# Hybrid layer: windowed attention, gated recurrence, squared-ReLU MLP, embedding gate

A Trainium2 kernel in Tile, and a series of changes to it. Each change is traced through the code, then its result is given.

The kernel computes one layer for 512 tokens and 1024 channels on one core, with activations held transposed as eight [128, 512] chunks. Weights come as units of [128, 1024]: `wsplit` loads each through the two-slot `wr` tag, ScalarE writes the high F32R half into `wh`, VectorE writes the remainder into `wl`, and `wload` keeps three units ahead of the one in use. Every `proj` call sums three F32R products per chunk in one PSUM bank of the four-slot `mm` tag, while transposes and norm sums use the two-slot `tr` tag. `rms_bcast` multiplies sums of squares by `ones` on TensorE to spread them over all partitions. Reads and writes are ordered by the tracked dependencies on each tile, and a tag's slot passes on when the last reader of its tile has finished.

## The inputs

The reference program's inputs, by name, type and shape:

~~~text
x: float32 [1, 512, 1024]
p: float32 [1, 1, 512, 256]
g_mix: float32 [1, 1024]
w_in: float32 [1, 1024, 5632]
conv_w: float32 [1, 4, 1024]
conv_b: float32 [1, 1024]
w_rg: float32 [1, 16, 64, 64]
b_rg: float32 [1, 1024]
w_ig: float32 [1, 16, 64, 64]
b_ig: float32 [1, 1024]
lru_lambda: float32 [1, 1024]
w_rnn_proj: float32 [1, 1024, 1024]
q_gain: float32 [1, 64]
k_gain: float32 [1, 64]
sinks: float32 [1, 16]
w_attn_proj: float32 [1, 1024, 1024]
w_out: float32 [1, 1024, 1024]
g_mlp: float32 [1, 1024]
w_up: float32 [1, 1024, 4096]
w_down: float32 [1, 4096, 1024]
g_ple: float32 [1, 1024]
w_ple_gate: float32 [1, 1024, 1024]
w_ple_proj: float32 [1, 256, 1024]
~~~

## The kernel

This version passes the check below.

~~~python
from contextlib import ExitStack
from functools import partial
import concourse.bass as bass
import concourse.tile as tile
from concourse import mybir
from concourse.masks import make_identity
from concourse._compat import with_exitstack
F32 = mybir.dt.float32
F32R = mybir.dt.float32r
AF = mybir.ActivationFunctionType
ALU = mybir.AluOpType
AX = mybir.AxisListType
PSUM = bass.MemoryType.PSUM
P = 128
S = 512
D = 1024
KC = D // P
HD = 64
NB = S // P
EPS = 1e-6
NEG = -3.0e38
U_QKV = 0
U_X = 12
U_GATE = 20
U_GB = 21
U_GA = 29
U_ATT = 37
U_G = 45
U_RNN = 53
U_OUT = 61
U_MLP = 69
U_PLE = 133
U_PG = 135
N_UNITS = 143
V_GMIX, V_GMLP, V_GPLE, V_CB, V_BRG, V_BIG, V_LAM, V_CW = 0, 8, 16, 24, 32, 40, 48, 56
N_VEC = 56 + 4 * 8
AHEAD = 3
F_BUFS = 24
W_BUFS = 4
N_WARM = 18
CUT = 6
LAG = 2
def weight_order():
    def run(u, n=KC):
        return list(range(u, u + n))
    o = run(U_QKV, 12) + run(U_GB) + run(U_GA)
    for m in range(KC + LAG):
        if m < KC:
            o.append(U_X + m)
        if m >= LAG:
            o.append(U_ATT + m - LAG)
    o += run(U_G) + run(U_RNN) + run(U_OUT) + run(U_MLP, 64) + run(U_PLE, 2) + run(U_PG)
    assert sorted(o + run(U_GATE, 1)) == list(range(N_UNITS))
    return o
@with_exitstack
def layer_kernel(ctx, tc, w_all, x_t, p_t, vecs, row, ctab, out_t):
    nc = tc.nc
    const = ctx.enter_context(tc.tile_pool(name="const", bufs=1))
    wp = ctx.enter_context(tc.tile_pool(name="wp", bufs=2))
    act = ctx.enter_context(tc.tile_pool(name="act", bufs=1))
    ps = ctx.enter_context(tc.tile_pool(name="ps", bufs=1, space=PSUM))
    E = mybir.EngineType
    ctx.enter_context(tc.manual_schedule(engines={E.PE, E.Activation, E.SP, E.Pool}))
    def rtile(name):
        return act.tile([P, 4, 2, S], F32R, tag="r", name=name, bufs=4)
    def rtiles(name):
        return [rtile(f"{name}{i}") for i in range(2)]
    def chunk(tiles, k):
        return tiles[k // 4][:, k % 4]
    def ftile(name):
        return act.tile([P, S], F32, tag="f", name=name, bufs=F_BUFS)
    def mm_ps(name):
        return ps.tile([P, S], F32, tag="mm", name=name, bufs=4)
    def tr_ps(name):
        return ps.tile([P, S], F32, tag="tr", name=name, bufs=2)
    order = weight_order()
    ready = {}
    def wissue(parts=1):
        u = order.pop(0)
        ready[u] = wsplit(u, wp, W_BUFS, parts)
    def wsplit(u, pool, bufs, parts=1):
        raw = wp.tile([P, 1024], F32, tag="wr", name=f"wr{u}", bufs=2)
        wh = pool.tile([P, 1024], F32R, tag="wh", name=f"wh{u}", bufs=bufs)
        wl = pool.tile([P, 1024], F32R, tag="wl", name=f"wl{u}", bufs=bufs)
        n = 1024 // parts
        cuts = [slice(i * n, (i + 1) * n) for i in range(parts)]
        for c in cuts:
            nc.sync.dma_start(raw[:, c], w_all[u][:, c])
        for c in cuts:
            nc.scalar.activation(wh[:, c], raw[:, c], AF.Copy)
            nc.vector.tensor_tensor(out=wl[:, c], in0=raw[:, c], in1=wh[:, c].bitcast(F32),
                                    op=ALU.subtract)
        return wh, wl
    def wload(u):
        while u not in ready or (order and len(ready) <= AHEAD):
            wissue()
        return ready.pop(u)
    def split(src, r):
        nc.scalar.activation(r[:, 0, :], src, AF.Copy)
        nc.vector.tensor_tensor(
            out=r[:, 1, :], in0=src, in1=r[:, 0, :].bitcast(F32), op=ALU.subtract
        )
    def split_scaled(src, scale, r):
        nc.scalar.activation(r[:, 0, :], src, AF.Copy, scale=scale)
        nc.vector.scalar_tensor_tensor(
            out=r[:, 1, :], in0=src, scalar=scale, in1=r[:, 0, :].bitcast(F32),
            op0=ALU.mult, op1=ALU.subtract,
        )
    def mm3(out, ah, al, bh, bl, start, stop):
        nc.tensor.matmul(out, ah, bh, start=start, stop=False)
        nc.tensor.matmul(out, ah, bl, start=False, stop=False)
        nc.tensor.matmul(out, al, bh, start=False, stop=stop)
    def proj(out, w, acts, ks=range(KC), kcs=KC, w0=0, t=slice(0, S)):
        wh, wl = w
        for k in ks:
            c = slice(w0 + k * P, w0 + (k + 1) * P)
            a = chunk(acts, k)
            mm3(out, wh[:, c], wl[:, c], a[:, 0, t], a[:, 1, t], k == 0, k == kcs - 1)
    vec = const.tile([P, N_VEC], F32, name="vec")
    nc.scalar.dma_start(vec, vecs)
    tab = const.tile([P, 768], F32, name="tab")
    rowb = const.tile([P, 144], F32, name="rowb")
    sinkb, qg, kg = rowb[:, 0:16], rowb[:, 16:80], rowb[:, 80:144]
    cosv = tab[:, 0:128].rearrange("p (n d) -> p n d", d=32)
    sinv = tab[:, 128:256].rearrange("p (n d) -> p n d", d=32)
    neg, after = tab[:, 256:384], tab[:, 384:512]
    keep = tab[:, 512:640], tab[:, 640:768]
    ident = const.tile([P, P], F32, name="ident")
    make_identity(nc, ident)
    ones = const.tile([P, P], F32, name="ones")
    nc.gpsimd.memset(ones, 1.0)
    mhalf = const.tile([P, 16], F32, name="mhalf")
    nc.gpsimd.memset(mhalf, -0.5)
    def col(v, m):
        return vec[:, v + m : v + m + 1]
    def rms_bcast(sqacc, name):
        pb = tr_ps(f"pb_{name}")
        nc.tensor.matmul(pb, ones, sqacc, start=True, stop=True)
        ms = ftile(f"ms_{name}")
        nc.vector.tensor_scalar(out=ms, in0=pb, scalar1=1.0 / D, scalar2=EPS,
                                op0=ALU.mult, op1=ALU.add)
        y = act.tile([P, S], F32, tag="rb", name=f"rb_{name}", bufs=1)
        nc.scalar.activation(y, ms, AF.Abs_reciprocal_sqrt)
        t = ftile(f"nt_{name}")
        nc.vector.tensor_tensor(out=t, in0=y, in1=y, op=ALU.mult)
        nc.vector.tensor_tensor(out=t, in0=t, in1=ms, op=ALU.mult)
        nc.vector.tensor_scalar(out=t, in0=t, scalar1=-0.5, scalar2=1.5,
                                op0=ALU.mult, op1=ALU.add)
        nc.vector.tensor_tensor(out=y, in0=y, in1=t, op=ALU.mult)
        return y
    def warm_up():
        pw = tr_ps("pw")
        for _ in range(N_WARM):
            nc.tensor.matmul(pw[:, 0:P], ident, ident, start=True, stop=True)
    def sq_accumulate(src, acc, first, name):
        t = acc if first else ftile(f"sq_{name}")
        nc.scalar.activation(t, src, AF.Square)
        if not first:
            nc.gpsimd.tensor_tensor(out=acc, in0=acc, in1=t, op=ALU.add)
    xg = rtiles("xg")
    sqx = ftile("sqx")
    warm_up()
    xs = []
    for k in range(KC):
        xs.append(ftile(f"x{k}"))
        nc.sync.dma_start(xs[k], x_t[k * P : (k + 1) * P, :])
        split_scaled(xs[k], col(V_GMIX, k), chunk(xg, k))
        if k % 2 == 0 and k < 6:
            wissue(2 if k == 0 else 1)
    for k in range(KC):
        sq_accumulate(xs[k], sqx, k == 0, f"x{k}")
    nc.sync.dma_start(rowb, row.broadcast_to([P, 144]))
    nc.sync.dma_start(tab, ctab)
    att_scope = ExitStack()
    att = att_scope.enter_context(tc.tile_pool(name="att", bufs=1))
    kt = [att.tile([P, 4, S], F32R, name=f"kt{i}") for i in range(2)]
    vt = att.tile([P, NB, 256], F32, name="vt")
    def qkv_group(grp, name, after=()):
        banks = [mm_ps(f"{name}{n}") for n in range(NB)]
        for kp in range(4):
            wh, wl = wload(U_QKV + grp * 4 + kp)
            for kk in range(2):
                k = 2 * kp + kk
                c = slice(kk * S, (kk + 1) * S)
                a = chunk(xg, k)
                for n in range(NB):
                    t = slice(n * P, (n + 1) * P)
                    mm3(banks[n], a[:, 0, t], a[:, 1, t], wh[:, c], wl[:, c],
                        k == 0, k == KC - 1)
            if kp < len(after):
                after[kp]()
        return banks
    msx = const.tile([P, NB], F32, name="msx")
    rtok = const.tile([P, NB], F32, name="rtok")
    e64 = const.tile([P, NB], F32, name="e64")
    def token_stats():
        ptk = tr_ps("ptk")
        for n in range(NB):
            nc.tensor.matmul(ptk[:, 2 * n : 2 * n + 2], sqx[:, n * P : (n + 1) * P],
                             ones[:, 0:2], start=True, stop=True)
        nc.vector.tensor_scalar(
            out=msx, in0=ptk[:, 0 : 2 * NB].rearrange("p (n t) -> p n t", t=2)[:, :, 0],
            scalar1=1.0 / D, scalar2=EPS, op0=ALU.mult, op1=ALU.add)
        nc.vector.tensor_scalar(out=e64, in0=msx, scalar1=HD * EPS, scalar2=None, op0=ALU.mult)
        nc.gpsimd.tensor_tensor(out=rtok, in0=msx, in1=mhalf[:, 0:NB], op=ALU.pow)
    def rope_tables(gain, mul, name):
        cc = const.tile([P, NB, HD], F32, name=f"cc_{name}")
        ss = const.tile([P, NB, HD], F32, name=f"ss_{name}")
        g1 = gain[:, 0:32].unsqueeze(1).broadcast_to([P, NB, 32])
        g2 = gain[:, 32:64].unsqueeze(1).broadcast_to([P, NB, 32])
        tt = nc.gpsimd.tensor_tensor
        tt(out=cc[:, :, 0:32], in0=cosv, in1=g1, op=ALU.mult)
        tt(out=cc[:, :, 32:64], in0=cosv, in1=g2, op=ALU.mult)
        tt(out=ss[:, :, 0:32], in0=sinv, in1=g2, op=ALU.mult)
        tt(out=ss[:, :, 32:64], in0=sinv, in1=g1, op=ALU.mult)
        ts = nc.gpsimd.tensor_scalar
        ts(out=ss[:, :, 0:32], in0=ss[:, :, 0:32], scalar1=-mul, scalar2=1.0,
           op0=ALU.mult, op1=ALU.mult)
        if mul != 1.0:
            ts(out=ss[:, :, 32:64], in0=ss[:, :, 32:64], scalar1=mul, scalar2=1.0,
               op0=ALU.mult, op1=ALU.mult)
            ts(out=cc, in0=cc, scalar1=mul, scalar2=1.0, op0=ALU.mult, op1=ALU.mult)
        return cc, ss
    def big(name):
        return att.tile([P, 4, 256], F32, tag="sm", name=name, bufs=2)
    def k_side(banks):
        kraw = big("kraw")
        for n in range(NB):
            nc.scalar.activation(kraw[:, n, :], banks[n][:, 0:256], AF.Copy)
            nc.vector.tensor_copy(vt[:, n, :], banks[n][:, 256:512])
        return kraw
    def k_scale(kraw):
        kn = big("kn")
        nc.scalar.activation(kn, kraw, AF.Square)
        sc = att.tile([P, NB, 4], F32, name="sck")
        nc.vector.tensor_reduce(out=sc, in_=kn.rearrange("p n (h d) -> p n h d", d=HD),
                                axis=AX.X, op=ALU.add)
        nc.vector.tensor_tensor(out=sc, in0=sc, in1=e64.unsqueeze(2).broadcast_to([P, NB, 4]),
                                op=ALU.add)
        nc.gpsimd.tensor_tensor(out=sc, in0=sc,
                                in1=mhalf.rearrange("p (n h) -> p n h", h=4), op=ALU.pow)
        for n in range(NB):
            nc.gpsimd.tensor_scalar(out=vt[:, n, :], in0=vt[:, n, :],
                                    scalar1=rtok[:, n : n + 1], scalar2=1.0,
                                    op0=ALU.mult, op1=ALU.mult)
        return kn, sc
    def k_rope(kraw, kn, sc):
        def heads(t):
            return t.rearrange("p n (h d) -> p n h d", d=HD)
        def bc(t, lo, hi):
            return t[:, :, lo:hi].unsqueeze(2).broadcast_to([P, NB, 4, hi - lo])
        tt = nc.vector.tensor_tensor
        tt(out=heads(kn), in0=heads(kraw), in1=sc.unsqueeze(3).broadcast_to([P, NB, 4, HD]),
           op=ALU.mult)
        tt(out=heads(kraw), in0=heads(kn), in1=bc(cck, 0, HD), op=ALU.mult)
        for lo, hi in ((0, 32), (32, 64)):
            b = ftile(f"kb{lo}").rearrange("p (n h d) -> p n h d", h=4, d=32)
            src = heads(kn)[:, :, :, 32 - lo : 64 - lo]
            dst = heads(kraw)[:, :, :, lo:hi]
            tt(out=b, in0=src, in1=bc(ssk, lo, hi), op=ALU.mult)
            tt(out=dst, in0=dst, in1=b, op=ALU.add)
    k2s = {}
    def k_split(kraw, n):
        k2 = att.tile([P, 2, 4, 2, HD], F32R, tag="qs", name=f"k2_{n}", bufs=2)
        krb = kraw[:, n, :].rearrange("p (h d) -> p h d", d=HD).unsqueeze(2).broadcast_to(
            [P, 4, 2, HD])
        nc.scalar.activation(k2[:, 0], krb, AF.Copy)
        nc.vector.tensor_tensor(out=k2[:, 1], in0=krb, in1=k2[:, 0].bitcast(F32),
                                op=ALU.subtract)
        k2s[n] = k2
    def k_transpose(n):
        k2 = k2s.pop(n)
        for i in range(2):
            pt = tr_ps(f"pkt{n}_{i}")
            for h in range(4):
                nc.tensor.transpose(
                    pt[:, h * P : (h + 1) * P],
                    k2[:, i, h].bitcast(F32).rearrange("p a d -> p (a d)"), ident)
            nc.vector.tensor_copy(kt[i][:, :, n * P : (n + 1) * P],
                                  pt.rearrange("p (h t) -> p h t", t=P))
    q_raw, q_sc, q_rot, q_t = {}, {}, {}, {}
    def q_evac(j, banks):
        for n in range(NB):
            raw = ftile(f"q{j}{n}")
            if n % 2 == 0:
                nc.scalar.activation(raw, banks[n], AF.Copy)
            else:
                nc.vector.tensor_copy(raw, banks[n])
            q_raw[4 * j + n] = raw
    def q_scale(u):
        n = u % NB
        sq = ftile(f"asq_{u}")
        nc.scalar.activation(sq, q_raw[u], AF.Square)
        sc = att.tile([P, 8], F32, tag="sc", name=f"sc_{u}", bufs=4)
        nc.vector.tensor_reduce(out=sc, in_=sq.rearrange("p (h d) -> p h d", d=HD),
                                axis=AX.X, op=ALU.add)
        nc.vector.tensor_scalar(out=sc, in0=sc, scalar1=e64[:, n : n + 1],
                                scalar2=None, op0=ALU.add)
        nc.gpsimd.tensor_tensor(out=sc, in0=sc, in1=mhalf[:, 0:8], op=ALU.pow)
        q_sc[u] = sc
    def q_rope(u):
        n = u % NB
        src = q_raw.pop(u).rearrange("p (h d) -> p h d", d=HD)
        a = ftile(f"ra_{u}").rearrange("p (h d) -> p h d", d=HD)
        b = ftile(f"rb_{u}").rearrange("p (h d) -> p h d", d=HD)
        tt = nc.vector.tensor_tensor
        def tb(t, lo, hi):
            return t[:, n, lo:hi].unsqueeze(1).broadcast_to([P, 8, hi - lo])
        tt(out=a, in0=src, in1=tb(ccq, 0, HD), op=ALU.mult)
        tt(out=b[:, :, 0:32], in0=src[:, :, 32:64], in1=tb(ssq, 0, 32), op=ALU.mult)
        tt(out=b[:, :, 32:64], in0=src[:, :, 0:32], in1=tb(ssq, 32, 64), op=ALU.mult)
        tt(out=a, in0=a, in1=b, op=ALU.add)
        q2 = att.tile([P, 8, 2, HD], F32R, tag="qs", name=f"q2_{u}", bufs=2)
        nc.scalar.activation(q2[:, :, 0, :], a, AF.Copy)
        q_rot[u] = a, q2
    def q_low(u):
        a, q2 = q_rot[u]
        nc.vector.tensor_tensor(out=q2[:, :, 1, :], in0=a, in1=q2[:, :, 0, :].bitcast(F32),
                                op=ALU.subtract)
    def q_transpose(u):
        _, q2 = q_rot.pop(u)
        for g in range(2):
            pt = tr_ps(f"pqt{u}{g}")
            for i in range(4):
                nc.tensor.transpose(
                    pt[:, i * P : (i + 1) * P],
                    q2[:, 4 * g + i].bitcast(F32).rearrange("p a d -> p (a d)"), ident)
            qt = att.tile([P, 4, P], F32R, tag="qt", name=f"qt{u}{g}", bufs=4)
            nc.scalar.activation(qt, pt.rearrange("p (h t) -> p h t", t=P), AF.Copy)
            q_t[u, g] = qt
    def window(u):
        n = u % NB
        return max(n - 1, 0), (2 if n else 1)
    probs, p_t_ = {}, {}
    def scores(u, g):
        kv = 2 * (u // NB) + g
        b0, nb = window(u)
        pss = ps.tile([P, 4, 256], F32, tag="S", name=f"S{u}{g}", bufs=1)
        for i in range(4):
            for part in range(2):
                nc.tensor.matmul(pss[:, i, :], q_t[u, g][:, i, :],
                                 kt[part][:, kv, b0 * P : b0 * P + 256],
                                 start=part == 0, stop=part == 1)
        return pss
    def heads4(m):
        return m.unsqueeze(1).broadcast_to([P, 4, P])
    def softmax_max(u, g, pss):
        kv = 2 * (u // NB) + g
        sm = big(f"sm{u}{g}").rearrange("p a b -> p (a b)")[:, 0 : 4 * P]
        sm = sm.rearrange("p (i c) -> p i c", c=P)
        if u % NB:
            nc.scalar.activation(sm, pss[:, :, P : 2 * P], AF.Copy)
            nc.vector.copy_predicated(sm, heads4(after.bitcast(mybir.dt.int32)), pss[:, :, 0:P])
        else:
            nc.vector.tensor_tensor(out=sm, in0=pss[:, :, 0:P], in1=heads4(neg), op=ALU.add)
        st = att.tile([P, 4, 4], F32, tag="st", name=f"st{u}{g}", bufs=4)
        m, ngm = st[:, 0], st[:, 1]
        scg = q_sc[u][:, 4 * g : 4 * g + 4]
        sk = sinkb[:, 4 * kv : 4 * kv + 4]
        nc.vector.tensor_reduce(out=m, in_=sm, axis=AX.X, op=ALU.max)
        nc.vector.tensor_tensor(out=m, in0=m, in1=scg, op=ALU.mult)
        nc.vector.tensor_tensor(out=m, in0=m, in1=sk, op=ALU.max)
        nc.vector.tensor_scalar(out=ngm, in0=m, scalar1=-1.0, scalar2=None, op0=ALU.mult)
        nc.vector.tensor_tensor(out=st[:, 3], in0=sk, in1=m, op=ALU.subtract)
        probs[u, g] = sm, st
    def softmax_exp(u, g):
        sm, st = probs[u, g]
        for i in range(4):
            nc.scalar.activation(sm[:, i, :], sm[:, i, :], AF.Exp, bias=st[:, 1, i : i + 1],
                                 scale=q_sc[u][:, 4 * g + i : 4 * g + i + 1],
                                 accum_out=st[:, 2, i : i + 1])
        nc.scalar.activation(st[:, 3], st[:, 3], AF.Exp)
    def softmax_norm(u, g):
        sm, st = probs[u, g]
        den = st[:, 2]
        nc.vector.tensor_tensor(out=den, in0=den, in1=st[:, 3], op=ALU.add)
        nc.vector.reciprocal(den, den)
        for i in range(4):
            nc.gpsimd.tensor_scalar(out=sm[:, i, :], in0=sm[:, i, :],
                                    scalar1=den[:, i : i + 1], scalar2=1.0,
                                    op0=ALU.mult, op1=ALU.mult)
    def p_transpose(u, g):
        sm, _ = probs[u, g]
        pt = tr_ps(f"ppt{u}{g}")
        for i in range(4):
            nc.tensor.transpose(pt[:, i * P : (i + 1) * P], sm[:, i, :], ident)
        p_t_[u, g] = pt
    def p_evac(u, g):
        pt = p_t_.pop((u, g))
        n = window(u)[1]
        for kb in range(n):
            prt = ftile(f"pt{u}{g}{kb}")
            if n == 1:
                nc.scalar.activation(prt, pt, AF.Copy)
            else:
                nc.vector.tensor_tensor(out=prt.rearrange("p (i t) -> p i t", t=P),
                                        in0=pt.rearrange("p (i t) -> p i t", t=P),
                                        in1=heads4(keep[kb]), op=ALU.mult)
            p_t_[u, g, kb] = prt
    def pv(u):
        po = mm_ps(f"po{u}")
        b0, nb = window(u)
        for kb in range(nb):
            for g in range(2):
                kv = 2 * (u // NB) + g
                nc.tensor.matmul(po[g * HD : (g + 1) * HD, :],
                                 vt[:, b0 + kb, kv * HD : (kv + 1) * HD],
                                 p_t_.pop((u, g, kb)), start=kb == 0, stop=kb == nb - 1)
        return po.rearrange("p (i t) -> p i t", t=P)
    def o_split(u, po):
        t = slice(u % NB * P, (u % NB + 1) * P)
        oj = o[u // NB]
        nc.scalar.activation(oj[:, :, 0, t], po, AF.Copy)
        nc.vector.tensor_tensor(out=oj[:, :, 1, t], in0=po, in1=oj[:, :, 0, t].bitcast(F32),
                                op=ALU.subtract)
    kv_banks = qkv_group(0, "pkv")
    kraw = k_side(kv_banks)
    ccq, ssq = rope_tables(qg, 1.0, "q")
    cck, ssk = rope_tables(kg, 8.0, "k")
    norm = {}
    def first_stats():
        token_stats()
        norm["k"] = k_scale(kraw)
        norm["x"] = rms_bcast(sqx, "x")
    lam = vec[:, V_LAM : V_LAM + 8]
    sp = const.tile([P, 8, 6], F32, name="sp")
    e_, s_, s2, pl, rl, c4 = (sp[:, :, i] for i in range(6))
    nc.scalar.activation(e_, lam, AF.Abs)
    nc.scalar.activation(e_, e_, AF.Exp, scale=-1.0)
    nc.vector.tensor_scalar(out=s_, in0=e_, scalar1=2.0, scalar2=None, op0=ALU.add)
    nc.vector.reciprocal(s_, s_)
    nc.vector.tensor_tensor(out=s_, in0=s_, in1=e_, op=ALU.mult)
    nc.vector.tensor_tensor(out=s2, in0=s_, in1=s_, op=ALU.mult)
    nc.vector.tensor_scalar(out=pl, in0=s2, scalar1=1.0 / 17, scalar2=None, op0=ALU.mult)
    for d in (15, 13, 11, 9, 7, 5, 3):
        nc.vector.scalar_tensor_tensor(out=pl, in0=pl, scalar=1.0 / d, in1=s2,
                                       op0=ALU.add, op1=ALU.mult)
    nc.vector.scalar_tensor_tensor(out=pl, in0=pl, scalar=1.0, in1=s_,
                                   op0=ALU.add, op1=ALU.mult)
    nc.vector.tensor_scalar(out=rl, in0=lam, scalar1=-1.0, scalar2=0.0,
                            op0=ALU.mult, op1=ALU.max)
    nc.vector.tensor_scalar(out=rl, in0=rl, scalar1=4.0, scalar2=None, op0=ALU.mult)
    cs = const.tile([P, 2, 8], F32, name="cs")
    nc.vector.scalar_tensor_tensor(out=cs[:, 0, :], in0=pl, scalar=8.0, in1=rl,
                                   op0=ALU.mult, op1=ALU.add)
    nc.vector.tensor_scalar(out=cs[:, 1, :], in0=cs[:, 0, :], scalar1=-2.0, scalar2=None,
                            op0=ALU.mult)
    q_banks = qkv_group(1, "pq0", [
        first_stats,
        lambda: k_rope(kraw, *norm["k"]),
        lambda: (k_split(kraw, 0), k_split(kraw, 1)),
    ])
    q_evac(0, q_banks)
    def q_first():
        q_scale(0)
        q_rope(0)
        q_low(0)
        q_scale(1)
    q_banks = qkv_group(2, "pq1", [
        lambda: (k_transpose(0), k_transpose(1), k_split(kraw, 2)),
        lambda: (k_transpose(2), k_split(kraw, 3), q_first()),
        lambda: k_transpose(3),
    ])
    q_transpose(0)
    rb = norm["x"]
    q_evac(1, q_banks)
    o = [rtile("o0"), rtile("o1")]
    gates = []
    def gate_evac(pg, name):
        gt = ftile(name)
        nc.vector.tensor_tensor(out=gt, in0=pg, in1=rb, op=ALU.mult)
        gates.append(gt)
    fills = [U_GB + m for m in range(KC)] + [U_GA + m for m in range(KC)]
    for u in range(8):
        s0 = scores(u, 0)
        softmax_max(u, 0, s0)
        w0 = wload(fills[len(gates)])
        p0 = mm_ps(f"pgate_{u}_0")
        proj(p0, w0, xg)
        if u:
            p_transpose(u - 1, 1)
            p_evac(u - 1, 1)
        softmax_exp(u, 0)
        if u < 7:
            q_rope(u + 1)
        softmax_norm(u, 0)
        if u < 7:
            q_low(u + 1)
        if u < 6:
            q_scale(u + 2)
        gate_evac(p0, f"gate_{u}_0")
        s1 = scores(u, 1)
        if u:
            o_split(u - 1, pv(u - 1))
        softmax_max(u, 1, s1)
        w1 = wload(fills[len(gates)])
        p1 = mm_ps(f"pgate_{u}_1")
        proj(p1, w1, xg, range(0, CUT))
        if u < 7:
            q_transpose(u + 1)
        softmax_exp(u, 1)
        softmax_norm(u, 1)
        proj(p1, w1, xg, range(CUT, KC))
        gate_evac(p1, f"gate_{u}_1")
        p_transpose(u, 0)
        p_evac(u, 0)
    gb, ga = gates[:KC], gates[KC:]
    rnn = None
    hr = [None] * KC
    conv, gw, batch = {}, [], []
    def x_scale(m, px):
        xb = ftile(f"xb{m}")
        nc.vector.tensor_tensor(out=xb, in0=px, in1=rb, op=ALU.mult)
        xc = rnn.tile([P, S], F32, tag="h", name=f"xc{m}", bufs=KC)
        nc.scalar.activation(xc, xb, AF.Identity, bias=col(V_CB, m), scale=col(V_CW + 24, m))
        conv[m] = xb, xc
    def x_conv(m):
        xb, xc = conv[m]
        for j in range(3):
            sft = 3 - j
            nc.vector.scalar_tensor_tensor(
                out=xc[:, sft:], in0=xb[:, : S - sft], scalar=col(V_CW + 8 * j, m),
                in1=xc[:, sft:], op0=ALU.mult, op1=ALU.add)
        xr = rnn.tile([P, 2, S], F32R, tag="xr", name=f"xr{m}", bufs=3)
        split(xc, xr)
        conv[m] = xc, xr
    def gate_unit(m):
        xc, xr = conv.pop(m)
        halves = [slice(0, HD), slice(HD, P)]
        pgs = [tr_ps(f"pg{m}_{j}") for j in range(2)]
        c = slice(m * P, (m + 1) * P)
        for i, (w, part) in enumerate(((0, 0), (0, 1), (1, 0))):
            for pg, rows in zip(pgs, halves):
                nc.tensor.matmul(pg, gw[w][rows, c], xr[rows, part, :],
                                 start=i == 0, stop=i == 2)
        r = ftile(f"r{m}")
        ig = rnn.tile([P, S], F32, tag="ig", name=f"ig{m}", bufs=4)
        for j, pg in enumerate(pgs):
            own, other = halves[j], halves[1 - j]
            nc.scalar.activation(r[own], pg[own], AF.Sigmoid, bias=col(V_BRG, m)[own])
            nc.scalar.activation(ig[own], pg[other], AF.Sigmoid, bias=col(V_BIG, m)[other])
        return m, xc, (r, ig)
    def gate_post(m, xc, both):
        r, ig = both
        nc.gpsimd.tensor_tensor(out=ig, in0=ig, in1=xc, op=ALU.mult)
        nc.scalar.activation(xc, r, AF.Tanh, scale=cs[:, 0, m : m + 1])
        batch.append((m, r, ig, xc))
    def decay_exp(pair):
        for m, r, ig, t in pair:
            nc.scalar.activation(r, r, AF.Exp, scale=cs[:, 1, m : m + 1])
    def decay(pair):
        for m, r, ig, t in pair:
            nc.vector.scalar_tensor_tensor(out=r, in0=r, scalar=1.0, in1=t,
                                           op0=ALU.add, op1=ALU.mult)
            nc.vector.tensor_scalar(out=r, in0=r, scalar1=-1.0, scalar2=1.0,
                                    op0=ALU.mult, op1=ALU.add)
        for m, r, ig, t in pair:
            nc.scalar.activation(t, t, AF.Sqrt)
    def scan(m, r, ig, t):
        nc.vector.scalar_tensor_tensor(out=t, in0=r, scalar=1.0, in1=t,
                                       op0=ALU.add, op1=ALU.mult)
        nc.vector.tensor_tensor(out=ig, in0=t, in1=ig, op=ALU.mult)
        nc.vector.tensor_tensor_scan(t, r, ig, 0.0, ALU.mult, ALU.add)
        hr[m] = t
    rnn_scope = ExitStack()
    later = [[], []]
    def att_evac(m, py):
        nc.vector.tensor_tensor(out=gb[m], in0=py, in1=gb[m], op=ALU.mult)
    py_last = None
    for m in range(KC + LAG):
        if m < KC:
            w = wload(U_X + m)
            px = mm_ps(f"px{m}")
            proj(px, w, xg, range(0, 4))
            if m == 0:
                p_transpose(7, 1)
                p_evac(7, 1)
            proj(px, w, xg, range(4, 8))
            if m == 0:
                po = pv(7)
                o_split(7, po)
                att_scope.close()
                rnn = rnn_scope.enter_context(tc.tile_pool(name="rnn", bufs=1))
                gw += wsplit(U_GATE, rnn, 1)
        if py_last:
            att_evac(*py_last)
        for f in later.pop(0):
            f()
        later.append([])
        if m < KC:
            x_scale(m, px)
        if LAG <= m < KC + LAG - 1:
            g = gate_unit(m - LAG)
        if m < KC:
            x_conv(m)
        for gt in gb[m : m + 1] or ga[4 * (m - KC) : 4 * (m - KC) + 4]:
            nc.scalar.activation(gt, gt, AF.Sigmoid)
        if m >= LAG:
            w = wload(U_ATT + m - LAG)
            py_last = m - LAG, mm_ps(f"pyb{m - LAG}")
            if m < KC + LAG - 1:
                gate_post(*g)
            proj(py_last[1], w, o)
            if m == KC + LAG - 1:
                gate_post(*gate_unit(m - LAG))
        if len(batch) == 2:
            pair = list(batch)
            batch.clear()
            decay_exp(pair)
            later[0].append(partial(decay, pair))
            later[1] += [partial(scan, *p) for p in pair]
    att_evac(*py_last)
    ys = rtiles("y")
    for m in range(KC):
        w = wload(U_G + m)
        pg = mm_ps(f"pgl{m}")
        proj(pg, w, xg)
        for f in later.pop(0) if later else ():
            f()
        gl = ftile(f"gl{m}")
        nc.vector.tensor_tensor(out=gl, in0=pg, in1=rb, op=ALU.mult)
        nc.scalar.activation(gl, gl, AF.Gelu_apprx_tanh)
        nc.vector.tensor_tensor(out=gl, in0=gl, in1=hr[m], op=ALU.mult)
        split(gl, chunk(ys, m))
    rnn_scope.close()
    ple = ctx.enter_context(tc.tile_pool(name="ple", bufs=1))
    mg = rtiles("mg")
    first = [(wload(U_RNN + m), mm_ps(f"pya{m}")) for m in range(2)]
    for w, py in first:
        proj(py, w, ys, range(0, KC - 1))
    for m in range(KC):
        w, py = first[m] if m < 2 else (wload(U_RNN + m), mm_ps(f"pya{m}"))
        proj(py, w, ys, range(KC - 1 if m < 2 else 0, KC))
        nc.vector.tensor_tensor(out=ga[m], in0=py, in1=ga[m], op=ALU.mult)
        nc.vector.tensor_tensor(out=ga[m], in0=ga[m], in1=gb[m], op=ALU.add)
        split(ga[m], chunk(mg, m))
    def reload(m):
        xk = ftile(f"xr{m}")
        nc.sync.dma_start(xk, x_t[m * P : (m + 1) * P, :])
        return xk
    x1, x1g = [reload(0)], rtiles("x1g")
    sq1 = ftile("sq1")
    for m in range(KC):
        w = wload(U_OUT + m)
        if m + 1 < KC:
            x1.append(reload(m + 1))
        po = mm_ps(f"pout{m}")
        proj(po, w, mg)
        nc.vector.tensor_tensor(out=x1[m], in0=po, in1=x1[m], op=ALU.add)
        split_scaled(x1[m], col(V_GMLP, m), chunk(x1g, m))
        sq_accumulate(x1[m], sq1, m == 0, f"x1_{m}")
    pr = ple.tile([P, 2, 2, S], F32R, name="pr")
    for k in range(2):
        pk = ftile(f"pk{k}")
        nc.sync.dma_start(pk, p_t[k * P : (k + 1) * P, :])
        split(pk, pr[:, k])
    sq2 = ftile("sq2")
    x2g = None
    for grp in range(4):
        us = rtiles(f"u{grp}_")
        for m in range(KC):
            w = wload(U_MLP + 16 * grp + m)
            pu = mm_ps(f"pu{grp}_{m}")
            proj(pu, w, x1g)
            if grp == 0 and m == 0:
                r1 = rms_bcast(sq1, "x1")
            y = ftile(f"up{grp}_{m}")
            nc.vector.tensor_tensor(out=y, in0=pu, in1=r1, op=ALU.mult)
            nc.vector.scalar_tensor_tensor(out=y, in0=y, scalar=0.0, in1=y,
                                           op0=ALU.max, op1=ALU.mult)
            split(y, chunk(us, m))
        if grp == 3:
            x2g = rtiles("x2g")
        for m in range(KC):
            w = wload(U_MLP + 16 * grp + 8 + m)
            pd = mm_ps(f"pd{grp}_{m}")
            proj(pd, w, us)
            nc.vector.tensor_tensor(out=x1[m], in0=pd, in1=x1[m], op=ALU.add)
            if grp == 3:
                split_scaled(x1[m], col(V_GPLE, m), chunk(x2g, m))
                sq_accumulate(x1[m], sq2, m == 0, f"x2_{m}")
    es = []
    for m in range(KC):
        if m % 4 == 0:
            w = wload(U_PLE + m // 4)
        pe = mm_ps(f"pe{m}")
        proj(pe, w, [pr], range(2), 2, (m % 4) * 256)
        e = ftile(f"e{m}")
        nc.scalar.activation(e, pe, AF.Copy)
        es.append(e)
    stores = []
    def store():
        m, t, y = stores.pop(0)
        nc.sync.dma_start(out_t[m * P : (m + 1) * P, t], y)
    for m in range(KC):
        w = wload(U_PG + m)
        parts = 2 if m == KC - 1 else 1
        for i in range(parts):
            pg = mm_ps(f"ppg{m}_{i}")
            t = slice(i * S // parts, (i + 1) * S // parts)
            proj(pg[:, t], w, x2g, t=t)
            if m == 0:
                r2 = rms_bcast(sq2, "x2")
            y = ftile(f"pgt{m}_{i}")[:, t]
            nc.vector.tensor_tensor(out=y, in0=pg[:, t], in1=r2[:, t], op=ALU.mult)
            nc.scalar.activation(y, y, AF.Sigmoid)
            nc.vector.tensor_tensor(out=y, in0=y, in1=es[m][:, t], op=ALU.mult)
            nc.vector.tensor_tensor(out=y, in0=y, in1=x1[m][:, t], op=ALU.add)
            stores.append((m, t, y))
        while len(stores) > (1 if order else 0):
            store()
def _units(w):
    import numpy as np
    n = w.shape[1] // P
    return np.ascontiguousarray(
        w.reshape(KC, P, n, P).transpose(2, 1, 0, 3)).reshape(n, P, KC * P)
def _pack(i):
    import numpy as np
    w_in = i["w_in"][0]
    xr, gr, q, k, v, ga, gb = np.split(w_in, [1024, 2048, 3072, 3328, 3584, 4608], axis=1)
    units = []
    for w in (np.concatenate([k, v], axis=1), q[:, :512], q[:, 512:]):
        units.append(w.reshape(4, 2, P, 512).transpose(0, 2, 1, 3).reshape(4, P, 1024))
    units.append(_units(xr))
    gate = np.zeros((P, KC, 2, 64), np.float32)
    for gi, w in enumerate((i["w_rg"][0], i["w_ig"][0])):
        for b in range(16):
            m, j = b // 2, b % 2
            gate[64 * j : 64 * j + 64, m, (gi + j) % 2, :] = w[b]
    units.append(gate.reshape(1, P, 1024))
    heads = [8 * j + 4 * g + c for j in range(2) for c in range(4) for g in range(2)]
    wa = i["w_attn_proj"][0].reshape(16, 64, 1024)[heads].reshape(1024, 1024)
    units += [_units(gb), _units(ga), _units(wa), _units(gr), _units(i["w_rnn_proj"][0]),
              _units(i["w_out"][0])]
    up, down = i["w_up"][0], i["w_down"][0]
    for g in range(4):
        units.append(_units(up[:, g * 1024 : (g + 1) * 1024]))
        units.append(_units(down[g * 1024 : (g + 1) * 1024]))
    units.append(i["w_ple_proj"][0].reshape(2, P, 2, 4, P).transpose(2, 1, 3, 0, 4)
                 .reshape(2, P, 1024))
    units.append(_units(i["w_ple_gate"][0]))
    w_all = np.concatenate(units, axis=0)
    assert w_all.shape == (N_UNITS, P, 1024)
    b_ig = i["b_ig"][0].reshape(8, 2, 64)[:, ::-1]
    vs = [i["g_mix"][0], i["g_mlp"][0], i["g_ple"][0], i["conv_b"][0], i["b_rg"][0],
          b_ig, i["lru_lambda"][0], *i["conv_w"][0]]
    vecs = np.concatenate([a.reshape(8, P).T for a in vs], axis=1)
    row = np.concatenate([i["sinks"][0], i["q_gain"][0], i["k_gain"][0]]).reshape(1, 144)
    inv = (10000.0 ** (-np.arange(0, 64, 2) / 64)).astype(np.float32)
    ang = np.arange(S, dtype=np.float32)[:, None] * inv[None, :]
    tabs = [t.reshape(NB, P, 32).transpose(1, 0, 2).reshape(P, 128)
            for t in (np.cos(ang), np.sin(ang))]
    qi, ci = np.arange(P)[:, None], np.arange(P)[None, :]
    own = ci <= qi
    ctab = np.concatenate(tabs + [np.where(own, 0.0, NEG), ~own, ~own.T, own.T],
                          axis=1).astype(np.float32)
    c = np.ascontiguousarray
    return {
        "in_w_all": c(w_all), "in_x_t": c(i["x"][0].T), "in_p_t": c(i["p"][0, 0].T),
        "in_vecs": c(vecs), "in_row": c(row), "in_ctab": c(ctab),
    }
def kernel(**inputs):
    import numpy as np
    import concourse.bacc as bacc
    from concourse.bass_utils import run_bass_kernel_spmd
    arrays = _pack({k: np.asarray(v) for k, v in inputs.items()})
    nc = bacc.Bacc("TRN2", target_bir_lowering=False, num_devices=1)
    args = [nc.dram_tensor(n, a.shape, mybir.dt.from_np(a.dtype), kind="ExternalInput").ap()
            for n, a in arrays.items()]
    out = nc.dram_tensor("out_0", (D, S), F32, kind="ExternalOutput").ap()
    with tile.TileContext(nc) as tc:
        layer_kernel(tc, *args, out)
    r = run_bass_kernel_spmd(nc, [arrays], core_ids=[0])
    return np.ascontiguousarray(r.results[0]["out_0"].T).reshape(1, S, D)
~~~

## The check

Each version is built for the chip and then run in the instruction-level simulator with its race detector on. The run must end, and the outputs must be finite and agree with the reference within bounds. A version can fail by a data race (a PSUM bank conflict among them), a semaphore race, a deadlock, NaN or inf, wrong values, a read of memory that it has not written, or a refusal by the build. The simulator fills memory that was never written with NaN and refuses most reads of bytes that still belong to an earlier tile. Tile gives a tile its slot at its first write; tiles of one tag take their slots in the order in which the code first writes them, while other ready work may be reordered; a deadlock over slots is found when the kernel is built.

## Change 1, to the kernel above

~~~diff
--- before.py
+++ after.py
@@ -127,8 +127,8 @@
     keep = tab[:, 512:640], tab[:, 640:768]
     ident = const.tile([P, P], F32, name="ident")
     make_identity(nc, ident)
-    ones = const.tile([P, P], F32, name="ones")
-    nc.gpsimd.memset(ones, 1.0)
+    ones = const.tile([P, P], F32R, name="ones")
+    nc.gpsimd.memset(ones.bitcast(F32), 1.0)
     mhalf = const.tile([P, 16], F32, name="mhalf")
     nc.gpsimd.memset(mhalf, -0.5)
     def col(v, m):
~~~

The change declares `ones` as an F32R tile and fills it with 1.0 through an F32 view, leaving its readers as they were. Two things are to be checked: whether the matmuls in `rms_bcast` and `token_stats` may pair `ones` with the F32 `sqacc` and `sqx`, and whether a `memset` through `bitcast(F32)` is a valid producer for an F32R operand.

`ones` is now F32R, while `sqx = ftile("sqx")`, `sq1` and `sq2` stay F32, because `ftile` declares `F32`. `token_stats` passes `sqx[:, n * P : (n + 1) * P]` as the stationary operand and `ones[:, 0:2]` as the moving one, so the call pairs F32 with F32R. A matmul with a float32 or float32r operand is legal only when both operands have the same type. The rest of the code keeps to this: `mm3` has F32R on both sides, and the transposes of F32R tiles use `.bitcast(F32)` against the F32 `ident`.

`rms_bcast` breaks the rule as well, with F32R `ones` and F32 `sqacc`. `warm_up` reads only `ident`, and `first_stats` calls `token_stats()` ahead of `rms_bcast(sqx, "x")`, so the pair in `token_stats` at `n = 0` is met first.

The `memset` writes `ones.bitcast(F32)`, a float32 output over the same 128 × 128 words, and 1.0 has no low mantissa bits to lose. That producer is valid. The build stops at the matmul into `ptk`.

Verdict: the build refuses it.

Result: the version was refused by the build.

~~~text
AssertionError: matmul: lhsT has dtype dt.float32 and rhs dt.float32r; when either input is float32 or float32r both must have the same dtype (the compiler back end fails NEFF generation with NCC_IBIR034 "Mixing of 32-bit and non-32-bit Matmult inputs not supported"); tensor_copy one operand into a tile of the other's dtype
  line 448, in layer_kernel: q_banks = qkv_group(1, "pq0", [
  line 191, in qkv_group: after[kp]()
  line 422, in first_stats: token_stats()
  line 199, in token_stats: nc.tensor.matmul(ptk[:, 2 * n : 2 * n + 2], sqx[:, n * P : (n + 1) * P],
~~~

## Change 2, to the kernel above

~~~diff
--- before.py
+++ after.py
@@ -127,15 +127,21 @@
     keep = tab[:, 512:640], tab[:, 640:768]
     ident = const.tile([P, P], F32, name="ident")
     make_identity(nc, ident)
-    ones = const.tile([P, P], F32, name="ones")
-    nc.gpsimd.memset(ones, 1.0)
+    ones = const.tile([P, P], F32R, name="ones")
+    nc.gpsimd.memset(ones.bitcast(F32), 1.0)
     mhalf = const.tile([P, 16], F32, name="mhalf")
     nc.gpsimd.memset(mhalf, -0.5)
     def col(v, m):
         return vec[:, v + m : v + m + 1]
-    def rms_bcast(sqacc, name):
+    def sq_split(sqacc, name):
+        sqs = [act.tile([P, S], F32R, tag="f", name=f"sq{i}_{name}", bufs=F_BUFS) for i in "hl"]
+        nc.scalar.activation(sqs[0], sqacc, AF.Copy)
+        nc.vector.tensor_tensor(out=sqs[1], in0=sqacc, in1=sqs[0].bitcast(F32), op=ALU.subtract)
+        return sqs
+    def rms_bcast(sqs, name):
         pb = tr_ps(f"pb_{name}")
-        nc.tensor.matmul(pb, ones, sqacc, start=True, stop=True)
+        for part in range(2):
+            nc.tensor.matmul(pb, ones, sqs[part], start=part == 0, stop=part == 1)
         ms = ftile(f"ms_{name}")
         nc.vector.tensor_scalar(out=ms, in0=pb, scalar1=1.0 / D, scalar2=EPS,
                                 op0=ALU.mult, op1=ALU.add)
@@ -197,7 +203,7 @@
         ptk = tr_ps("ptk")
         for n in range(NB):
             nc.tensor.matmul(ptk[:, 2 * n : 2 * n + 2], sqx[:, n * P : (n + 1) * P],
-                             ones[:, 0:2], start=True, stop=True)
+                             ones[:, 0:2].bitcast(F32), start=True, stop=True)
         nc.vector.tensor_scalar(
             out=msx, in0=ptk[:, 0 : 2 * NB].rearrange("p (n t) -> p n t", t=2)[:, :, 0],
             scalar1=1.0 / D, scalar2=EPS, op0=ALU.mult, op1=ALU.add)
@@ -418,10 +424,11 @@
     ccq, ssq = rope_tables(qg, 1.0, "q")
     cck, ssk = rope_tables(kg, 8.0, "k")
     norm = {}
+    sqs_x = sq_split(sqx, "x")
     def first_stats():
         token_stats()
         norm["k"] = k_scale(kraw)
-        norm["x"] = rms_bcast(sqx, "x")
+        norm["x"] = rms_bcast(sqs_x, "x")
     lam = vec[:, V_LAM : V_LAM + 8]
     sp = const.tile([P, 8, 6], F32, name="sp")
     e_, s_, s2, pl, rl, c4 = (sp[:, :, i] for i in range(6))
@@ -649,6 +656,7 @@
         nc.vector.tensor_tensor(out=x1[m], in0=po, in1=x1[m], op=ALU.add)
         split_scaled(x1[m], col(V_GMLP, m), chunk(x1g, m))
         sq_accumulate(x1[m], sq1, m == 0, f"x1_{m}")
+    sqs_1 = sq_split(sq1, "x1")
     pr = ple.tile([P, 2, 2, S], F32R, name="pr")
     for k in range(2):
         pk = ftile(f"pk{k}")
@@ -663,7 +671,7 @@
             pu = mm_ps(f"pu{grp}_{m}")
             proj(pu, w, x1g)
             if grp == 0 and m == 0:
-                r1 = rms_bcast(sq1, "x1")
+                r1 = rms_bcast(sqs_1, "x1")
             y = ftile(f"up{grp}_{m}")
             nc.vector.tensor_tensor(out=y, in0=pu, in1=r1, op=ALU.mult)
             nc.vector.scalar_tensor_tensor(out=y, in0=y, scalar=0.0, in1=y,
@@ -679,35 +687,47 @@
             if grp == 3:
                 split_scaled(x1[m], col(V_GPLE, m), chunk(x2g, m))
                 sq_accumulate(x1[m], sq2, m == 0, f"x2_{m}")
-    es = []
-    for m in range(KC):
-        if m % 4 == 0:
-            w = wload(U_PLE + m // 4)
-        pe = mm_ps(f"pe{m}")
-        proj(pe, w, [pr], range(2), 2, (m % 4) * 256)
-        e = ftile(f"e{m}")
-        nc.scalar.activation(e, pe, AF.Copy)
-        es.append(e)
+    sqs_2 = sq_split(sq2, "x2")
     stores = []
     def store():
         m, t, y = stores.pop(0)
         nc.sync.dma_start(out_t[m * P : (m + 1) * P, t], y)
+    def embed(m, w, t):
+        pe = mm_ps(f"pe{m}_{t.start}")
+        proj(pe[:, t], w, [pr], range(2), 2, (m % 4) * 256, t=t)
+        return pe
+    def finish(m, e, y, t):
+        nc.vector.tensor_tensor(out=y[:, t], in0=e[:, t], in1=y[:, t], op=ALU.mult)
+        nc.vector.tensor_tensor(out=y[:, t], in0=y[:, t], in1=x1[m][:, t], op=ALU.add)
+        stores.append((m, t, y[:, t]))
+    full = slice(0, S)
+    es = []
+    w = wload(U_PLE)
+    for m in range(4):
+        es.append(ftile(f"e{m}"))
+        nc.scalar.activation(es[m], embed(m, w, full), AF.Copy)
+    ys = []
     for m in range(KC):
         w = wload(U_PG + m)
+        pg = mm_ps(f"ppg{m}")
+        proj(pg, w, x2g)
+        if m == 0:
+            r2 = rms_bcast(sqs_2, "x2")
+        y = ftile(f"pgt{m}")
+        nc.vector.tensor_tensor(out=y, in0=pg, in1=r2, op=ALU.mult)
+        nc.scalar.activation(y, y, AF.Sigmoid)
+        ys.append(y)
+        if m < 4:
+            finish(m, es[m], y, full)
+        if len(stores) > 1:
+            store()
+    w = wload(U_PLE + 1)
+    for m in range(4, KC):
         parts = 2 if m == KC - 1 else 1
         for i in range(parts):
-            pg = mm_ps(f"ppg{m}_{i}")
             t = slice(i * S // parts, (i + 1) * S // parts)
-            proj(pg[:, t], w, x2g, t=t)
-            if m == 0:
-                r2 = rms_bcast(sq2, "x2")
-            y = ftile(f"pgt{m}_{i}")[:, t]
-            nc.vector.tensor_tensor(out=y, in0=pg[:, t], in1=r2[:, t], op=ALU.mult)
-            nc.scalar.activation(y, y, AF.Sigmoid)
-            nc.vector.tensor_tensor(out=y, in0=y, in1=es[m][:, t], op=ALU.mult)
-            nc.vector.tensor_tensor(out=y, in0=y, in1=x1[m][:, t], op=ALU.add)
-            stores.append((m, t, y))
-        while len(stores) > (1 if order else 0):
+            finish(m, embed(m, w, t), ys[m], t)
+        while stores:
             store()
 def _units(w):
     import numpy as np
~~~

The change feeds `rms_bcast` F32R halves made by `sq_split` against an F32R `ones`, and moves the use of the second embedding unit and its final products behind the gate loop. Two things are to be checked: whether every matmul on `ones` gets operands of matching, properly produced types, and whether `wh`, `wl` and `f` slots suffice while `U_PLE + 1`, `es` and `ys` stay live.

`rms_bcast` pairs F32R `ones` with `sqs[part]`. `sq_split` returns a list of two [P, S] F32R tiles, one written by `nc.scalar.activation` and one by the subtraction, and the callers pass `sqs_x`, `sqs_1` and `sqs_2`. `token_stats` views `ones[:, 0:2]` as F32 beside F32 `sqx`. The `memset` writes an F32 view, and 1.0 keeps its value as F32R. Every pair matches.

`wload(U_PLE)` leaves units 134, 135 and 136 ready. `wload(U_PG + m)` then issues one unit for each m from 0 to 5, 137 to 142. Unit 134 keeps one of four slots; the new unit takes the slot of the unit read by the projection before it, first 133 and then 135 onward. Those projections do not read 134, so each slot comes free.

In tag `f`, eight `x1`, four `es`, eight `ys`, two `sqs_2` tiles, `ms` and `t` make 24, which is `F_BUFS`. `sq2` is last read in `sq_split`, and the last four of the list end with `rms_bcast` at m = 0.

Verdict: it passes the check.

Result: the version passed the check.

## Change 3, to the kernel above

~~~diff
--- before.py
+++ after.py
@@ -183,10 +183,13 @@
                 k = 2 * kp + kk
                 c = slice(kk * S, (kk + 1) * S)
                 a = chunk(xg, k)
-                for n in range(NB):
-                    t = slice(n * P, (n + 1) * P)
-                    mm3(banks[n], a[:, 0, t], a[:, 1, t], wh[:, c], wl[:, c],
-                        k == 0, k == KC - 1)
+                todo = [(n, i) for n in range(NB) for i in range(3)]
+                if grp == k == 0:
+                    todo.sort(key=lambda v: v[1] == 2)
+                for n, i in todo:
+                    part, w = ((0, wh), (1, wh), (0, wl))[i]
+                    nc.tensor.matmul(banks[n], a[:, part, n * P : (n + 1) * P], w[:, c],
+                                     start=k == 0 and i == 0, stop=k == KC - 1 and i == 2)
             if kp < len(after):
                 after[kp]()
         return banks
~~~

The change issues the three products of each block in `qkv_group` in a new sequence, and for the first block of group 0 defers all `wl` products behind the `wh` ones. Two things are to be checked: whether each of the four `banks` keeps its own accumulation, opened once by its first matmul, and whether the `(part, w)` pairs are the three products `mm3` formed.

`banks` holds four `mm_ps` tiles of [128, 512] F32, 2 KiB per partition, so each fills one PSUM bank. `start` is true only for `k == 0 and i == 0`, once per bank in a group, and `stop` only for `k == KC - 1 and i == 2`. For group 0 at k = 0 the sort is stable: pairs (0,0), (0,1), (1,0) up to (3,1) come first, then (0,2) to (3,2). In every bank `i = 0` still leads. The Trainium skill's page "PSUM — Partial Sum Buffer" says that the opening matmul clears the written bits of its own bank only, so interleaving four banks disturbs none of them. Each bank receives 8 × 3 = 24 matmuls.

`mm3` formed high × `wh`, high × `wl` and low × `wh`. The tuple gives `(0, wh)`, `(1, wh)` and `(0, wl)`: high × `wh`, low × `wh`, high × `wl`. The set is the same, with the same slices `n * P : (n + 1) * P` and `c`. Only the sequence of additions differs, and the tracked dependencies still hold each matmul until its half is written.

Verdict: it passes the check.

Result: the version passed the check.

## Change 4, to the kernel above

~~~diff
--- before.py
+++ after.py
@@ -49,7 +49,7 @@
             o.append(U_X + m)
         if m >= LAG:
             o.append(U_ATT + m - LAG)
-    o += run(U_G) + run(U_RNN) + run(U_OUT) + run(U_MLP, 64) + run(U_PLE, 2) + run(U_PG)
+    o += run(U_G) + run(U_RNN) + run(U_OUT) + run(U_MLP, 64) + run(U_PLE, 1) + run(U_PG) + run(U_PLE + 1, 1)
     assert sorted(o + run(U_GATE, 1)) == list(range(N_UNITS))
     return o
 @with_exitstack
~~~

The change moves unit `U_PLE + 1` behind the `U_PG` units in the weight order and leaves the loops that consume the units as they are. Two things are to be checked: whether `wload(U_PLE + 1)` in the `es` loop can be served within the `W_BUFS` slots of `wh` and `wl`, and whether the `order` test in the store loop still drains every store.

`wload(U_PLE)` issues unit 137 and pops 133, leaving 135, 136 and 137 ready. At `m == 4` the `es` loop calls `wload(U_PLE + 1)`. Unit 134 now stands last in `order`, so `while u not in ready` issues 138, 139 and on to 142 ahead of 134.

Tag `wh` has four slots. Units 135 to 137 hold three, and 138 takes the one that 133 leaves after `pe3`. Unit 139 finds none free. The readers of 135 to 138 are the `proj(pg[:, t], ...)` calls; the first writes `ppg0_0`, a tile of tag `mm` whose first write follows that of `pe4`. `pe4` reads 134, and 134 is written into `wh` after 139. So 139 waits for 135's slot, 135 for `ppg0_0`, `ppg0_0` for `pe4`, `pe4` for 134, and 134 for 139. The two `wr` slots fill with 139 and 140 behind it.

After that call `order` is empty, so the store loop's bound is 0 and it drains every store. That place holds, but the circle leaves no schedule.

Verdict: it deadlocks.

Result: the version deadlocked.

~~~text
DeadlockException: Deadlock detected!
Tile wh139_6116 (needed by I-6119, InstActivation from kernel.py::90) is waiting for a slot of tag 'wh' of pool 'wp' (bufs=4); all of that tag's slots are held by wh135_5994, wh136_6031, wh137_6068, wh138_6110.
Tile wr141_6127 (needed by I-6130, InstDMACopy from kernel.py::88) is waiting for a slot of tag 'wr' of pool 'wp' (bufs=2); all of that tag's slots are held by wr139_6115, wr140_6121.
If the tiles on a line above must be live at the same time, raise bufs= for their tag or give some of them another tag.
  line 771, in kernel: with tile.TileContext(nc) as tc:
~~~

## Change 5, on top of change 2

~~~diff
--- before.py
+++ after.py
@@ -49,7 +49,7 @@
             o.append(U_X + m)
         if m >= LAG:
             o.append(U_ATT + m - LAG)
-    o += run(U_G) + run(U_RNN) + run(U_OUT) + run(U_MLP, 64) + run(U_PLE, 2) + run(U_PG)
+    o += run(U_G) + run(U_RNN) + run(U_OUT) + run(U_MLP, 64) + run(U_PLE, 1) + run(U_PG) + run(U_PLE + 1, 1)
     assert sorted(o + run(U_GATE, 1)) == list(range(N_UNITS))
     return o
 @with_exitstack
@@ -127,21 +127,22 @@
     keep = tab[:, 512:640], tab[:, 640:768]
     ident = const.tile([P, P], F32, name="ident")
     make_identity(nc, ident)
-    ones = const.tile([P, P], F32R, name="ones")
-    nc.gpsimd.memset(ones.bitcast(F32), 1.0)
+    ones = const.tile([P, P], F32, name="ones")
+    nc.gpsimd.memset(ones, 1.0)
+    ones_r = const.tile([P, P], F32R, name="ones_r")
+    nc.gpsimd.tensor_copy(ones_r, ones)
     mhalf = const.tile([P, 16], F32, name="mhalf")
     nc.gpsimd.memset(mhalf, -0.5)
     def col(v, m):
         return vec[:, v + m : v + m + 1]
     def sq_split(sqacc, name):
-        sqs = [act.tile([P, S], F32R, tag="f", name=f"sq{i}_{name}", bufs=F_BUFS) for i in "hl"]
-        nc.scalar.activation(sqs[0], sqacc, AF.Copy)
-        nc.vector.tensor_tensor(out=sqs[1], in0=sqacc, in1=sqs[0].bitcast(F32), op=ALU.subtract)
+        sqs = act.tile([P, 2, S], F32R, tag="sqs", name=f"sqs_{name}", bufs=1)
+        split(sqacc, sqs)
         return sqs
     def rms_bcast(sqs, name):
         pb = tr_ps(f"pb_{name}")
         for part in range(2):
-            nc.tensor.matmul(pb, ones, sqs[part], start=part == 0, stop=part == 1)
+            nc.tensor.matmul(pb, ones_r, sqs[:, part, :], start=part == 0, stop=part == 1)
         ms = ftile(f"ms_{name}")
         nc.vector.tensor_scalar(out=ms, in0=pb, scalar1=1.0 / D, scalar2=EPS,
                                 op0=ALU.mult, op1=ALU.add)
@@ -203,7 +204,7 @@
         ptk = tr_ps("ptk")
         for n in range(NB):
             nc.tensor.matmul(ptk[:, 2 * n : 2 * n + 2], sqx[:, n * P : (n + 1) * P],
-                             ones[:, 0:2].bitcast(F32), start=True, stop=True)
+                             ones[:, 0:2], start=True, stop=True)
         nc.vector.tensor_scalar(
             out=msx, in0=ptk[:, 0 : 2 * NB].rearrange("p (n t) -> p n t", t=2)[:, :, 0],
             scalar1=1.0 / D, scalar2=EPS, op0=ALU.mult, op1=ALU.add)
~~~

The change moves `U_PLE + 1` last in the weight order, keeps `ones` in F32 beside an F32R copy `ones_r`, and gives the split squares their own `sqs` tag. Two things are to be checked: whether `ones_r` and each half of `sqs` are valid F32R operands in `rms_bcast`, and whether all open pools fit in SBUF with the added tiles.

`ones_r` is F32R and written by `tensor_copy` from the F32 `ones`. `sqs` is an F32R tile [P, 2, S] whose halves `split` writes with `activation` and a subtraction. `rms_bcast` pairs F32R with F32R, and `token_stats` pairs F32 `sqx` with F32 `ones`. These operands are valid, and the weight order matches the `wload` calls.

Per partition, `const` takes 9.8 KiB, 0.5 KiB of it for `ones_r`. `wp` takes 8 + 16 + 16 = 40 KiB. `act` takes 64 KiB for `r`, 48 for `f`, 2 for `rb` and 4 for the new `sqs` tag: 118 KiB. The sum is 167.8 KiB. The Trainium skill's page "SBUF — State Buffer" puts the usable space at about 208 KiB, so about 40.2 KiB remain.

`att` opens while those three are open and needs 16 for `kt`, 4 for `vt`, 8 each for `sm`, `qs` and `qt`, and 0.4 for the small tiles: 44.4 KiB. It falls about 4.2 KiB short. `rnn`, with 44 KiB, does not fit either, but opens only after `att_scope.close()`; the build stops at `att`.

Verdict: the build refuses it.

Result: the version was refused by the build.

~~~text
ValueError: Not enough space for pool "att" with 44.4375 kb per partition, max_allocated=0 in MemoryType.SB. There was 40.03125 kb per partition left
  Pool allocated at kernel.py:182
  line 793, in kernel: layer_kernel(tc, *args, out)
~~~

## Change 6, on top of change 2

~~~diff
--- before.py
+++ after.py
@@ -49,7 +49,7 @@
             o.append(U_X + m)
         if m >= LAG:
             o.append(U_ATT + m - LAG)
-    o += run(U_G) + run(U_RNN) + run(U_OUT) + run(U_MLP, 64) + run(U_PLE, 2) + run(U_PG)
+    o += run(U_G) + run(U_RNN) + run(U_OUT) + run(U_MLP, 64) + run(U_PLE, 1) + run(U_PG) + run(U_PLE + 1, 1)
     assert sorted(o + run(U_GATE, 1)) == list(range(N_UNITS))
     return o
 @with_exitstack
~~~

The change moves unit `U_PLE + 1` from directly after `U_PLE` to the end of the weight order. Two things are to be checked: whether the order in which `wissue` now writes the units agrees with the sequence of `wload` calls after the MLP, and whether the `W_BUFS` slots of `wh` and `wl` are released in time for each unit issued ahead.

`wissue` pops units from the front of `order`, whose tail is now 133, then 135 to 142, then 134. In the version it starts from, the calls after the MLP are `wload(U_PLE)`, `wload(U_PG + m)` for m = 0 to 7, and `wload(U_PLE + 1)`. The ten units agree one for one, and the `assert` still sees every unit once.

`wload(U_PLE)` leaves 135, 136 and 137 ready. Each of the next six calls finds three ready units and issues one: 138 at m = 0, up to 142 at m = 4, and 134 at m = 5. Then `order` is empty and nothing more is issued. At each issue three of the `W_BUFS = 4` slots hold ready units, and the fourth belongs to the unit popped one call earlier. Unit 133 is read by `pe0` to `pe3`, 135 by `ppg0`, and so on to 139 by `ppg4`, whose slot 134 takes. Those projections read only units written ahead of them, so every slot is released. `wl` moves in step with `wh`, and a `wr` slot is free once both halves of its unit are written.

Verdict: it passes the check.

Result: the version passed the check.

## Change 7, to the kernel above

~~~diff
--- before.py
+++ after.py
@@ -37,8 +37,8 @@
 AHEAD = 3
 F_BUFS = 24
 W_BUFS = 4
-N_WARM = 18
-CUT = 6
+N_WARM = 8
+CUT = 4
 LAG = 2
 def weight_order():
     def run(u, n=KC):
~~~

The change lowers `N_WARM` from 18 to 8 and `CUT` from 6 to 4, giving fewer warm-up matmuls and an earlier split of the second gate projection. Two things are to be checked: whether the two `proj` calls on `p1` still form one complete accumulation around `q_transpose(u + 1)`, and whether no result depends on the number of matmuls into `pw`.

`proj(p1, w1, xg, range(0, CUT))` now covers k = 0 to 3 and `proj(p1, w1, xg, range(CUT, KC))` covers k = 4 to 7, twelve matmuls each. `start` is true only at `k == 0` and `stop` only at `k == kcs - 1`, with `kcs` = 8 in both calls, so the 24 matmuls open once and close once. Between them `q_transpose(u + 1)` writes `pqt` tiles of tag `tr`. `p1` is a whole bank of tag `mm`, and 4 `mm` + 2 `tr` + 2 for `S` make the eight banks, so no transpose touches the bank of `p1`. The transposes read `q2` from `q_rope(u + 1)` and `q_low(u + 1)`, both printed ahead of the split projection, so moving it from k = 6 to k = 4 adds no wait on `p1`. `w1` keeps its slot until the second call.

`warm_up` runs `N_WARM` matmuls of `ident` with `ident` into `pw[:, 0:P]`, each with `start=True, stop=True`. `pw` is local to that function and is returned to no one. Eight writes instead of eighteen change no value, and its `tr` slot is released after the last of them.

Verdict: it passes the check.

Result: the version passed the check.
